# A change to a kernel

A Trainium2 kernel in Tile for eight cores. Each change is traced through the code before it is run; then its result is given, and at the end why.

## The inputs

From the reference program:

~~~python
D_MODEL = 1024
BATCH = 1
SEQ = 512
DEPTH = 2
GRID_W = 64
CTX_LEN = 256
EPS = 1e-6
D_LRU = 384
LRU_BLOCKS = 6
LRU_BLOCK_DIM = D_LRU // LRU_BLOCKS
LRU_CONV = 4
LRU_C = 8.0
MLA_HEADS = 6
MLA_NOPE = 64
MLA_ROPE = 32
MLA_V = 64
MLA_Q_RANK = 384
MLA_KV_RANK = 256
MLA_SCALE = (MLA_NOPE + MLA_ROPE) ** -0.5
ROPE_PAIRS = MLA_ROPE // 4
ROPE_THETA = 10000.0
ATTN_BLOCK = 128
D_HY = 256
HY_CONV = 3
HY_ORDER = 2
HY_BANDS = 8
HY_EMB = 1 + 2 * HY_BANDS
HY_FFN = 64
D_MIX = D_LRU + MLA_HEADS * MLA_V + D_HY
D_IN = 2 * D_LRU + MLA_Q_RANK + MLA_KV_RANK + MLA_ROPE + 3 * D_HY
IN_SPLITS = [D_LRU, 2 * D_LRU, 2 * D_LRU + MLA_Q_RANK,
             2 * D_LRU + MLA_Q_RANK + MLA_KV_RANK,
             2 * D_LRU + MLA_Q_RANK + MLA_KV_RANK + MLA_ROPE]
PEER_HEADS = 8
PEER_NKEYS = 128
PEER_EXPERTS = PEER_NKEYS * PEER_NKEYS
PEER_DQ = 256
PEER_TOPK = 16
PEER_BLOCK = 128
kernel_name = "hybrid_rglru_mla_hyena_peer_prefix_dit"
F32 = jnp.float32
~~~

The reference program's inputs, by name, type and shape, before any split over the cores:

~~~text
x: bfloat16 [1, 512, 1024]
c: bfloat16 [1, 1024]
ctx: bfloat16 [1, 256, 1024]
c_ctx: bfloat16 [1024]
w_mod: bfloat16 [2, 1024, 6144]
b_mod: bfloat16 [2, 6144]
norm1_g: bfloat16 [2, 1024]
norm2_g: bfloat16 [2, 1024]
w_in: bfloat16 [2, 1024, 2208]
w_out: bfloat16 [2, 1024, 1024]
lru_conv_w: bfloat16 [2, 4, 384]
lru_conv_b: bfloat16 [2, 384]
lru_wr: bfloat16 [2, 2, 6, 64, 64]
lru_br: bfloat16 [2, 2, 384]
lru_wi: bfloat16 [2, 2, 6, 64, 64]
lru_bi: bfloat16 [2, 2, 384]
lru_lambda: bfloat16 [2, 2, 384]
mla_q_norm_g: bfloat16 [2, 384]
mla_wqb: bfloat16 [2, 384, 576]
mla_kv_norm_g: bfloat16 [2, 256]
mla_wkvb: bfloat16 [2, 256, 768]
hy_conv_w: bfloat16 [2, 3, 768]
hy_conv_b: bfloat16 [2, 768]
hy_f_w1: bfloat16 [2, 17, 64]
hy_f_b1: bfloat16 [2, 64]
hy_f_w2: bfloat16 [2, 64, 64]
hy_f_b2: bfloat16 [2, 64]
hy_f_w3: bfloat16 [2, 64, 1024]
hy_f_freq: bfloat16 [2, 64]
hy_decay: bfloat16 [2, 4, 256]
hy_skip: bfloat16 [2, 2, 256]
peer_wq: bfloat16 [2, 1024, 2048]
peer_keys: bfloat16 [2, 2, 128, 128]
peer_u: bfloat16 [2, 16384, 1024]
peer_v: bfloat16 [2, 16384, 1024]
final_g: bfloat16 [1024]
~~~

## The kernel

This version passes the check below. Parts that the changes do not touch are left out, as marked.

~~~python
import math
import ml_dtypes
import numpy as np
import concourse.bass as bass
import concourse.tile as tile
from concourse import mybir
BF = mybir.dt.bfloat16
FH = mybir.dt.float16
F32 = mybir.dt.float32
U32 = mybir.dt.uint32
ALU = mybir.AluOpType
ACT = mybir.ActivationFunctionType
AX = mybir.AxisListType
GROUPS = [list(range(8))]
CORES = ("core_a", "core_b", "hbm")
EPS = 1e-6
MLA_SCALE = 96.0 ** -0.5
TWO_PI = 2.0 * math.pi
def dbg(name, ap):
    pass
def input_shard_spec():
    return {
        "x": (None, CORES, None),
        "ctx": (None, CORES, None),
        "w_mod": (None, None, CORES),
        "b_mod": (None, CORES),
        "peer_u": (None, CORES, None),
        "peer_v": (None, CORES, None),
    }
# ... lines 30 to 36 left out
    fwd = np.concatenate([re, im], axis=1)
# ... lines 38 to 43 left out
    fwd = fwd.reshape(4, 128, 1024).transpose(1, 0, 2).reshape(128, 4096)
    inv = inv.reshape(8, 128, 512).transpose(1, 0, 2).reshape(128, 4096)
    return fwd.astype(np.float16), inv.astype(np.float16)
def _zfeat():
    cols = []
    for L in (512, 256):
        t = np.arange(L, dtype=np.float32) / np.float32(L)
        bands = np.linspace(1e-4, 7, 8, dtype=np.float32)
        w = np.float32(2 * math.pi) * t[:, None] * bands[None, :]
        cols.append(np.concatenate([t[:, None], np.cos(w), np.sin(w)], axis=1).T)
    return np.concatenate(cols, axis=1).astype(np.float32)
def _trow():
    return np.concatenate([np.arange(L, dtype=np.float32) / L for L in (512, 256)])
def _rope():
    inv = 10000.0 ** (-np.arange(8, dtype=np.float32) / 8)
    out = np.zeros((8, 96, 2, 32), np.float32)
    out[:, :, 0, :] = 1.0
    for r in range(8):
        for j in range(64):
            ar, ac = r * inv, j * inv
            out[r, j, 0] = np.concatenate([np.cos(ar), np.cos(ar), np.cos(ac), np.cos(ac)])
            out[r, j, 1] = np.concatenate([-np.sin(ar), np.sin(ar), -np.sin(ac), np.sin(ac)])
    return out
def exchange(tc, items):
    nc = tc.nc
    with tc.collective(
        replica_groups=GROUPS, shared_outs=[o for o, _, _ in items], sems=1
    ) as cc:
        sem = cc.sems[0]
        inc = 0
        for out, in_, kind in items:
            if kind == "ag":
                inc += cc.remote_dma_broadcast_einops(
                    out, in_, remote_sem=sem, repeat="R p f -> S p R f"
                )
            else:
                inc += cc.remote_dma_broadcast_einops(
                    out, in_, remote_sem=sem, rearrange="R p S f -> S p R f"
                )
        cc.wait_inc(sem, inc, acquire=[o for o, _, _ in items])
CAND = [16 // (a + 1) for a in range(16)]
def kernel(tc, ins, outs):
    nc = tc.nc
    V, S, T, G = nc.vector, nc.scalar, nc.tensor, nc.gpsimd
    D = nc.sync
# ... lines 89 to 93 left out
    ):
        def keep(shape, dt, name):
            return kp.tile(shape, dt, name=name)
        def work(shape, dt, name, tag=None, bufs=1):
            return wp.tile(shape, dt, name=name, tag=tag or name, bufs=bufs)
        def sm(dt=F32, n=512):
            return pp.tile([128, n], dt, name="sm", tag="sm", bufs=4)
        def bg():
            return pp.tile([128, 2, 512], F32, name="bg", tag="bg", bufs=2)
# ... lines 103 to 115 left out
        c_iota = nc.inline_tensor(
            np.tile(np.arange(128), (128, 1)).astype(np.float16), name="c_iota"
# ... lines 118 to 124 left out
        c_code = nc.inline_tensor(np.tile(code, (128, 1)).astype(np.int32), name="c_code")
        cin = keep([128, 2, 8], BF, "cin")
        D.dma_start(out=cin[:, 0, :], in_=ins["c"][0, :].rearrange("(p k) -> p k", p=128))
        D.dma_start(out=cin[:, 1, :], in_=ins["c_ctx"][:].rearrange("(p k) -> p k", p=128))
        wmod = []
        wmod2 = work([128, 2, 8, 768], BF, "wmod2", tag="act")
# ... lines 131 to 136 left out
        S.dma_start(out=xin[0:64, :], in_=ins["x"][0])
        S.dma_start(out=xin[64:96, :], in_=ins["ctx"][0])
        idf = keep([128, 128], F32, "idf")
        S.dma_start(out=idf[:], in_=c_id[:])
        ident = keep([128, 128], BF, "ident")
        V.tensor_copy(out=ident[:], in_=idf[:])
        idh = keep([128, 128], FH, "idh")
        V.tensor_copy(out=idh[:], in_=idf[:])
        R = {}
# ... lines 146 to 149 left out
            def __init__(self, n, which):
                self.st = work([n, 128], BF, f"st{which}")
                V.memset(self.st[:], 0.0)
                self.n, self.which, self.row = n, which, 0
            def add(self, name, n, src, cols=128, at=0, advance=True, shape=None, eng=None):
                dst = self.st[self.row : self.row + n, at : at + cols]
                if shape is not None:
                    dst = dst.rearrange("r (a b) -> r a b", a=shape)
                (eng or D).dma_start(out=dst, in_=src)
                R[name] = (self.which, self.row)
                if advance:
                    self.row += n
            def done(self):
                assert self.row == self.n
                p = sm(BF, 1024)
                T.transpose(p[:, 0 : self.n], self.st[:], ident[0 : self.n, 0 : self.n])
                V.tensor_copy(out=vecs[self.which][:], in_=p[:, 0 : self.n])
        def vr(name, i, n):
            w, r = R[name]
            return vecs[w][:, r + i : r + i + n]
        def vc(name, i=0, p0=0, p1=128):
            w, r = R[name]
            return vecs[w][p0:p1, r + i : r + i + 1]
        def filter_vectors():
            rc = Rows(10, 2)
            rc.add("fb1", 2, ins["hy_f_b1"][:, :], cols=64, eng=G)
            rc.add("ffr", 2, ins["hy_f_freq"][:, :], cols=64, eng=G)
            rc.add("fb2", 2, ins["hy_f_b2"][:, :], cols=64, eng=G)
            rc.add("dec", 2, ins["hy_decay"][:, :, h32], shape=4)
            R["skip"] = (2, rc.row)
            D.dma_start(
                out=rc.st[rc.row : rc.row + 2, :].rearrange("r (o d c) -> r o d c", o=2, d=2)[:, :, 0, :],
                in_=ins["hy_skip"][:, :, h32],
            )
            rc.row += 2
            rc.done()
        def late_vectors():
            rb = Rows(40, 1)
            rb.add("fg", 8, ins["final_g"].rearrange("(j p) -> j p", p=128), eng=G)
            rb.add("qg", 6, ins["mla_q_norm_g"].rearrange("l (j p) -> (l j) p", p=128), eng=G)
            rb.add("kvg", 4, ins["mla_kv_norm_g"].rearrange("l (j p) -> (l j) p", p=128), eng=G)
            rb.add("lcw", 8, ins["lru_conv_w"][:, :, b64].rearrange("l j c -> (l j) c"), cols=64)
            rb.add("lcb", 2, ins["lru_conv_b"][:, b64], cols=64, advance=False)
            rb.add("lcb", 2, ins["lru_conv_b"][:, b64], cols=64, at=64)
            for nm, key in (("br", "lru_br"), ("bi", "lru_bi"), ("lam", "lru_lambda")):
                rb.add(nm, 2, ins[key][:, :, b64], shape=2)
            rb.add("hcw", 6, ins["hy_conv_w"].rearrange("l j (g c) -> (l j) g c", g=3)[:, :, h32], cols=96, shape=3)
            rb.done()
        ones = keep([128, 128], BF, "ones")
        V.memset(ones[:], 1.0)
        sel = keep([128, 128], FH, "sel")
        iota = keep([128, 128], FH, "iota")
        iox = keep([128, 128, 12], FH, "iox")
        codes = keep([128, 178], U32, "codes")
# ... lines 204 to 215 left out
        V.memset(lp[:], 0.0)
        kvTs = keep([128, 5, 96], BF, "kvTs")
        V.memset(kvTs[:], 0.0)
        V.memset(kvTs[96:97, 4, 0:64], -1e30)
        ra = Rows(44, 0)
        ra.add("b_mod", 12, ins["b_mod"].rearrange("l (j p) -> (l j) p", p=128), eng=S)
        ra.add("n1g", 16, ins["norm1_g"].rearrange("l (j p) -> (l j) p", p=128), eng=S)
        ra.add("n2g", 16, ins["norm2_g"].rearrange("l (j p) -> (l j) p", p=128), eng=S)
        ra.done()
        sil = keep([128, 4, 8], BF, "sil")
        cf = keep([128, 2, 8], F32, "cf")
        th0 = keep([128, 2, 8], F32, "th0")
        S.activation(th0[:], cin[:], ACT.Tanh, scale=0.5)
        V.scalar_tensor_tensor(out=cf[:], in0=th0[:], scalar=1.0, in1=cin[:], op0=ALU.add, op1=ALU.mult)
        V.tensor_scalar(out=cf[:], in0=cf[:], scalar1=0.5, scalar2=None, op0=ALU.mult)
        V.tensor_copy(out=sil[:, 0:2, :], in_=cf[:])
        V.tensor_tensor(out=sil[:, 2:4, :], in0=cf[:], in1=sil[:, 0:2, :], op=ALU.subtract)
        mods = {}
        def modulation(l):
            mp = sm()
            for j in range(6):
                for k in range(8):
                    T.matmul(mp[:, j * 4 : j * 4 + 4], wmod[l][:, k, j * 128 : (j + 1) * 128],
                             sil[:, :, k], start=(k == 0), stop=(k == 7))
            mpv = mp[:, 0:24].rearrange("p (j s r) -> p j s r", j=6, s=2)
            ml = keep([128, 6, 2], F32, f"ml{l}")
            V.tensor_tensor(
                out=ml[:], in0=mpv[:, :, 0, :],
                in1=vr("b_mod", 6 * l, 6).unsqueeze(2).to_broadcast([128, 6, 2]),
                op=ALU.add)
            V.tensor_tensor(out=ml[:], in0=ml[:], in1=mpv[:, :, 1, :], op=ALU.add)
            mg = keep([128, 8, 12], F32, f"mg{l}")
            exchange(tc, [(mg[:], ml[:].rearrange("p j r -> p (j r)"), "ag")])
            mv = mg[:].rearrange("p R (j r) -> p (R j) r", r=2)
            ac = keep([128, 2, 8, 2], F32, f"ac{l}")
            for n, (kind, gname) in enumerate(((1, "n1g"), (4, "n2g"))):
                gc = vr(gname, 8 * l, 8).unsqueeze(2).to_broadcast([128, 8, 2])
                V.scalar_tensor_tensor(out=ac[:, n], in0=mv[:, kind * 8 : kind * 8 + 8, :], scalar=1.0,
                                       in1=gc, op0=ALU.add, op1=ALU.mult)
            mods[l] = (mv, ac)
        def rsqrt_cols(out_ap, in_ap, scale):
            p = in_ap.shape[0]
            S.activation(out_ap, in_ap, ACT.Sqrt, scale=scale, bias=epsc[0:p, :])
            V.reciprocal(out=out_ap, in_=out_ap)
        def norm_mod(l, n, T_, name):
# ... lines 261 to 273 left out
            for a, b, ty in segs:
                A = ac[:, n, :, ty : ty + 1].to_broadcast([128, 8, b - a])
                B = mv[:, 24 * n : 24 * n + 8, ty : ty + 1].to_broadcast([128, 8, b - a])
# ... lines 277 to 279 left out
        def add_gated(l, kind, ps_ap, c0, c1, ta, tb):
            mv, _ = mods[l]
            for a, b, ty in ((0, 64, 0), (64, 96, 1)):
                a, b = max(a, ta), min(b, tb)
                if a >= b:
                    continue
                gt = mv[:, kind * 8 + c0 : kind * 8 + c1, ty : ty + 1].to_broadcast([128, c1 - c0, b - a])
                tmp = work([128, c1 - c0, b - a], F32, f"ag{ty}", tag=f"ag{ty}", bufs=2)
                V.tensor_tensor(out=tmp[:], in0=ps_ap[:, :, a - ta : b - ta], in1=gt, op=ALU.mult)
                V.tensor_tensor(out=xT[:, c0:c1, a:b], in0=xT[:, c0:c1, a:b], in1=tmp[:], op=ALU.add)
        def load_mla(l, W):
            w_in = ins["w_in"][l]
            wi3 = w_in.rearrange("(k p) n -> p k n", p=128)
            W["mla"] = []
            for n in range(2):
                wm = work([128, 4, 672], BF, f"w_mla{n}", tag=("gsA", "gsB")[n])
                D.dma_start(out=wm[:], in_=wi3[:, 4 * n : 4 * n + 4, 768:1440])
                W["mla"].append(wm)
        def load_own(l, W, dep=None):
            wi3 = ins["w_in"][l].rearrange("(k p) n -> p k n", p=128)
            W["own"] = work([128, 8, 224], BF, "w_own", tag="wqB")
            if dep is not None:
                hold(W["own"][0:1, 0, 0:224:32], dep)
            D.dma_start(out=W["own"][:, :, 0:64], in_=wi3[:, :, b64])
            D.dma_start(out=W["own"][:, :, 64:128], in_=wi3[:, :, bass.ds(blk * 64 + 384, 64)])
            for g in range(3):
                D.dma_start(out=W["own"][:, :, 128 + 32 * g : 160 + 32 * g],
                            in_=wi3[:, :, bass.ds(pid * 32 + 1440 + 256 * g, 32)])
        def load_q(l, W, dep=None):
# ... lines 309 to 317 left out
            for c in range(2):
                for hh in range(2):
                    tp = sm(BF, 1024)
                    for h3 in range(3):
                        h = hh * 3 + h3
                        T.transpose(tp[:, h3 * 128 : h3 * 128 + 128], W["kvb"][:, c, h * 128 : h * 128 + 128], ident[:])
                    for half in range(2):
                        V.tensor_copy(
                            out=W["kT"][64 * half : 64 * half + 64, hh * 3 : hh * 3 + 3, c * 128 : c * 128 + 128],
                            in_=tp[0:64, 0:384].rearrange("p (h c) -> p h c", h=3))
        def load_rest(l, W):
            W["g"] = work([64, 2, 2, 64], BF, "w_g")
            for n, key in enumerate(("lru_wr", "lru_wi")):
                D.dma_start(out=W["g"][:, n], in_=ins[key][l, :, bass.ds(blk, 1)].rearrange("d o i e -> i (d o) e"))
            W["hd"] = work([97, 3, 96], BF, "w_hd")
            V.memset(W["hd"][:], 0.0)
            D.dma_start(out=W["hd"][96:97, 1, :].rearrange("p (g c) -> p g c", g=3),
                        in_=ins["hy_conv_b"][l : l + 1].rearrange("o (g c) -> o g c", g=3)[:, :, h32])
            for j in range(3):
                V.tensor_scalar(out=W["hd"][0:96, j, :], in0=idf[0:96, 0:96], scalar1=vc("hcw", 3 * l + j, 0, 96),
                                scalar2=None, op0=ALU.mult)
            W["ld"] = work([64, 4, 128], BF, "w_ld")
            for j in range(4):
                for h in range(2):
                    V.tensor_scalar(out=W["ld"][:, j, 64 * h : 64 * h + 64], in0=idf[0:64, 0:64],
                                    scalar1=vc("lcw", 4 * l + j, 0, 64), scalar2=None, op0=ALU.mult)
            sp = work([128, 8], F32, "sp")
            lam = vc("lam", l)
            V.tensor_scalar(out=sp[:, 0:1], in0=lam, scalar1=-1.0, scalar2=0.0, op0=ALU.mult, op1=ALU.max)
            V.scalar_tensor_tensor(out=sp[:, 1:2], in0=sp[:, 0:1], scalar=2.0, in1=lam, op0=ALU.mult, op1=ALU.add)
            S.activation(sp[:, 1:2], sp[:, 1:2], ACT.Exp, scale=-1.0)
            V.tensor_scalar(out=sp[:, 2:3], in0=sp[:, 1:2], scalar1=1.0, scalar2=None, op0=ALU.add)
            S.activation(sp[:, 3:4], sp[:, 2:3], ACT.Ln)
            V.tensor_scalar(out=sp[:, 4:5], in0=sp[:, 2:3], scalar1=-1.0, scalar2=1e-30, op0=ALU.add, op1=ALU.max)
            V.reciprocal(out=sp[:, 4:5], in_=sp[:, 4:5])
            V.tensor_tensor(out=sp[:, 3:4], in0=sp[:, 3:4], in1=sp[:, 4:5], op=ALU.mult)
            V.tensor_tensor(out=sp[:, 3:4], in0=sp[:, 3:4], in1=sp[:, 1:2], op=ALU.mult)
            V.tensor_scalar(out=sp[:, 5:6], in0=sp[:, 1:2], scalar1=-0.5, scalar2=1.0, op0=ALU.mult, op1=ALU.add)
            V.tensor_tensor(out=sp[:, 5:6], in0=sp[:, 5:6], in1=sp[:, 1:2], op=ALU.mult)
            V.tensor_tensor(out=sp[:, 3:4], in0=sp[:, 3:4], in1=sp[:, 5:6], op=ALU.max)
            V.tensor_tensor(out=sp[:, 3:4], in0=sp[:, 3:4], in1=sp[:, 0:1], op=ALU.add)
            W["s"] = work([128, 4], F32, "w_s")
            V.tensor_scalar(out=W["s"][:, 0:1], in0=sp[:, 3:4], scalar1=-4.0, scalar2=None, op0=ALU.mult)
            V.tensor_scalar(out=W["s"][:, 1:2], in0=sp[:, 3:4], scalar1=-8.0, scalar2=None, op0=ALU.mult)
            V.tensor_scalar(out=W["s"][:, 2:3], in0=vc("br", l), scalar1=0.5, scalar2=None, op0=ALU.mult)
            V.tensor_scalar(out=W["s"][:, 3:4], in0=vc("bi", l), scalar1=0.5, scalar2=None, op0=ALU.mult)
        def load_wo(l, W):
            W["o"] = work([128, 11, 1024], BF, "w_o", tag="act")
            w_out = ins["w_out"][l]
            G.memset(W["o"][64:128, 6:8, :], 0.0)
            D.dma_start(out=W["o"][32:64, 0:8, :], in_=w_out[768:1024].rearrange("(s p) n -> p s n", p=32))
            D.dma_start(out=W["o"][64:128, 0:6, :], in_=w_out[0:384].rearrange("(s p) n -> p s n", p=64))
            D.dma_start(out=W["o"][0:32, 0:8, :], in_=w_out[768:1024].rearrange("(s p) n -> p s n", p=32))
            D.dma_start(out=W["o"][:, 8:11, :], in_=w_out[384:768].rearrange("(s p) n -> p s n", p=128))
        def load_dft(dep=None):
            fwd = work([128, 4, 1024], FH, "fwd", tag="A8")
            if dep is not None:
                hold(fwd[0:1, 0, 0:1], dep)
            D.dma_start(out=fwd[:].rearrange("p a b -> p (a b)"), in_=c_fwd[:])
            inv = work([128, 8, 512], FH, "inv", tag="B8")
            if dep is not None:
                hold(inv[0:1, 0, 0:1], dep)
            D.dma_start(out=inv[:].rearrange("p a b -> p (a b)"), in_=c_inv[:])
            return fwd, inv
        def sin_layer(l, ps, bias, nm):
            arg = work([64, 2, 384], F32, "sarg", tag="m3c")
            V.tensor_scalar(out=arg[:], in0=ps[0:64, :, 0:384], scalar1=bias, scalar2=vc("ffr", l, 0, 64),
                            op0=ALU.add, op1=ALU.mult)
            kk = work([64, 2, 384], F32, "skk", tag="m3d")
            MAGIC = 12582912.0
# ... lines 388 to 392 left out
            S.activation(hh[:], arg[:], ACT.Sin)
            return hh
        def filter_load(l):
            w1f = work([17, 64], BF, "hw1")
            G.dma_start(out=w1f[:], in_=ins["hy_f_w1"][l])
            w1 = work([17, 64], F32, "hw1f")
            V.tensor_copy(out=w1[:], in_=w1f[:])
            w2 = work([64, 64], BF, "hw2")
            G.dma_start(out=w2[:], in_=ins["hy_f_w2"][l])
            w3 = work([64, 4, 32], BF, "hw3")
            D.dma_start(out=w3[:], in_=ins["hy_f_w3"][l].rearrange("i (g c) -> i g c", g=4)[:, :, h32])
            z = work([17, 768], F32, "hz", tag="m3e")
            G.dma_start(out=z[:], in_=c_z[:])
            trow = work([128, 768], F32, "htr", tag="m3a")
            G.dma_start(out=trow[:], in_=c_t[0:1, :].partition_broadcast(128))
            return w1, w2, w3, z, trow
        def filter_taps(l, w1, w2, w3, z, trow):
            p1 = bg()
            for n in range(2):
                T.matmul(p1[0:64, n, 0:384], w1[:], z[:, n * 384 : n * 384 + 384], start=True, stop=True)
            h1 = sin_layer(l, p1, vc("fb1", l, 0, 64), "a")
            p2 = bg()
            for n in range(2):
                T.matmul(p2[0:64, n, 0:384], w2[:], h1[:, n, :], start=True, stop=True)
            h2 = sin_layer(l, p2, vc("fb2", l, 0, 64), "b")
            p3 = bg()
            for n in range(2):
                T.matmul(p3[:, n, 0:384], w3[:].rearrange("i g c -> i (g c)"), h2[:, n, :], start=True, stop=True)
            nd = work([128, 1], F32, "hnd")
            V.tensor_scalar(out=nd[:], in0=vc("dec", l), scalar1=-1.0, scalar2=None, op0=ALU.mult)
            kT = work([128, 768], F32, "hk", tag="m3b")
            S.activation(trow[:], trow[:], ACT.Exp, scale=nd[:])
            V.tensor_tensor(out=kT[:].rearrange("p (a b) -> p a b", a=2), in0=p3[:, :, 0:384],
                            in1=trow[:].rearrange("p (a b) -> p a b", a=2), op=ALU.mult)
            ss = work([128, 2], F32, "hss")
            for n, (a, b) in enumerate(((0, 512), (512, 768))):
                S.activation(trow[:, a:b], kT[:, a:b], ACT.Square, accum_out=ss[:, n : n + 1])
            rsqrt_cols(ss[:], ss[:], 1.0)
            kh = work([128, 768], FH, "hkh", tag="mjunk")
            for n, (a, b) in enumerate(((0, 512), (512, 768))):
                V.tensor_scalar(out=kT[:, a:b], in0=kT[:, a:b], scalar1=ss[:, n : n + 1], scalar2=None, op0=ALU.mult)
                for o in range(2):
                    V.memset(kT[64 * o + 32 : 64 * o + 64, a : a + 1], 0.0)
                V.tensor_tensor(out=kT[:, a : a + 1], in0=kT[:, a : a + 1], in1=vc("skip", l), op=ALU.add)
            V.tensor_copy(out=kh[:], in_=kT[:])
            return kh
        def hyena_spectra(l, kh, fwd):
            pm = work([128, 2, 6, 2, 32], FH, "hpm", tag="unB")
            for t2 in range(2):
                tp = sm(FH, 1024)
                for t in range(3):
                    tt = t2 * 3 + t
                    T.transpose(tp[:, t * 128 : t * 128 + 128], kh[:, tt * 128 : tt * 128 + 128], idh[:])
                kt = work([128, 3, 2, 2, 32], F32, "hkt", tag="unA")
                V.tensor_copy(out=kt[:].rearrange("p a b c d -> p (a b c d)"), in_=tp[:, 0:384])
                for n, op in enumerate((ALU.add, ALU.subtract)):
                    V.tensor_tensor(out=pm[:, n, t2 * 3 : t2 * 3 + 3], in0=kt[:, :, :, 0, :], in1=kt[:, :, :, 1, :], op=op)
            KA = work([128, 4, 2, 2, 32], F32, f"hKA{l}")
            KB = work([128, 4, 2, 2, 32], F32, f"hKB{l}")
            KN = work([1, 2, 2, 32], F32, f"hKN{l}")
            kp_ = bg()
            for half in range(2):
                for c in range(4):
                    o4 = kp_[:, half, c * 128 : c * 128 + 128].rearrange("p (s w) -> p s w", s=2)
                    for kk in range(4):
                        fc = fwd[:, kk, half * 512 + c * 128 : half * 512 + c * 128 + 128]
                        if kk < 2:
                            rhs = pm[:, half, kk : kk + 5 : 4].rearrange("p s o w -> p s (o w)")
                            T.matmul(o4, fc, rhs, start=(kk == 0), stop=False, skip_group_check=True)
                        else:
                            rhs = pm[:, half, kk].rearrange("p o w -> p (o w)")
                            T.matmul(o4[:, 0, :], fc, rhs, start=False, stop=(kk == 3), skip_group_check=True)
            nyq = sm()
            for kk in range(4):
                if kk < 2:
                    rhs = pm[:, 0, kk : kk + 5 : 4].rearrange("p s o w -> p s (o w)")
                    T.matmul(nyq[0:1, 0:128].rearrange("p (s w) -> p s w", s=2), fwd[:, kk, 512:513], rhs,
                             start=(kk == 0), stop=False, skip_group_check=True)
                else:
                    rhs = pm[:, 0, kk].rearrange("p o w -> p (o w)")
                    T.matmul(nyq[0:1, 0:64], fwd[:, kk, 512:513], rhs, start=False, stop=(kk == 3), skip_group_check=True)
            fl = "p c s o w -> p (c s o w)"
            sc = 1.0 / 32.0
            V.tensor_scalar(out=KA[:].rearrange(fl), in0=kp_[:, 0, :], scalar1=sc, scalar2=None, op0=ALU.mult)
            V.tensor_scalar(out=KB[:].rearrange(fl), in0=kp_[:, 1, :], scalar1=sc, scalar2=None, op0=ALU.mult)
            V.tensor_scalar(out=KN[:].rearrange("p s o w -> p (s o w)"), in0=nyq[0:1, 0:128], scalar1=sc, scalar2=None, op0=ALU.mult)
            V.memset(KB[0:1, 0:1].rearrange(fl), 0.0)
            return KA, KB, KN
        def lru_load(l, pl, need_ctx):
            S.activation(lp[:, 2:514], pl[0:64, 0, :], ACT.Copy)
            V.tensor_copy(out=lp[:, 517:773], in_=pl[0:64, 1, 0:256])
            gl = work([128, 768], F32, "gl", tag="m3a")
            S.activation(gl[64:128, 256:768], pl[64:128, 0, :], ACT.Gelu_apprx_tanh)
            if need_ctx:
                S.activation(gl[64:128, 0:256], pl[64:128, 1, 0:256], ACT.Gelu_apprx_tanh)
            return gl
        def lru_stage(l, W, gl, need_ctx):
            xcb = work([128, 768], FH, "xcb")
            for c0, n, src in ((256, 512, 0), (0, 256, 515)):
                cv = sm()
                for j in range(4):
                    T.matmul(cv[:, 0:n], W["ld"][:, j, :], lp[:, src + j : src + j + n], start=(j == 0), stop=(j == 3))
                V.tensor_scalar(out=xcb[:, c0 : c0 + n], in0=cv[:, 0:n], scalar1=vc("lcb", l), scalar2=None, op0=ALU.add)
            tg = []
            for n in range(2):
                tt = work([128, 768], F32, f"tg{n}", tag=("m3b", "m3c")[n])
                for hf in range(2):
                    gp = sm()
                    T.matmul(gp[:, 0:384], W["g"][:, n].rearrange("i d e -> i (d e)"),
                             xcb[0:64, hf * 384 : hf * 384 + 384], start=True, stop=True)
                    S.activation(tt[:, hf * 384 : hf * 384 + 384], gp[:, 0:384], ACT.Tanh, scale=0.5,
                                 bias=W["s"][:, 2 + n : 3 + n])
                tg.append(tt)
            tr, ti = tg
            V.scalar_tensor_tensor(out=ti[:], in0=ti[:], scalar=1.0, in1=xcb[:], op0=ALU.add, op1=ALU.mult)
            a = work([128, 768], F32, "la", tag="m3d")
            th = work([128, 768], F32, "lth", tag="m3e")
            S.activation(th[:], tr[:], ACT.Tanh, scale=W["s"][:, 0:1], bias=W["s"][:, 0:1])
            S.activation(a[:], tr[:], ACT.Exp, scale=W["s"][:, 0:1], bias=W["s"][:, 0:1])
            S.activation(tr[:], tr[:], ACT.Exp, scale=W["s"][:, 1:2], bias=W["s"][:, 1:2])
            V.scalar_tensor_tensor(out=th[:], in0=tr[:], scalar=1.0, in1=th[:], op0=ALU.add, op1=ALU.mult)
            S.activation(th[:], th[:], ACT.Sqrt, scale=-0.25)
            V.tensor_tensor(out=th[:], in0=th[:], in1=ti[:], op=ALU.mult)
            h = work([128, 768], FH, "lh")
            V.tensor_tensor_scan(out=h[0:64, :], data0=a[0:64, :], data1=th[0:64, :], initial=0.0, op0=ALU.mult, op1=ALU.add)
            V.tensor_tensor_scan(out=h[64:128, 255::-1], data0=a[64:128, 255::-1], data1=th[64:128, 255::-1],
                                 initial=0.0, op0=ALU.mult, op1=ALU.add)
            V.tensor_tensor_scan(out=h[64:128, 767:255:-1], data0=a[64:128, 767:255:-1], data1=th[64:128, 767:255:-1],
                                 initial=h[64:128, 0:1], op0=ALU.mult, op1=ALU.add)
            return h
        def lru_finish(h, gl, need_ctx):
            for c0, n, t0 in ((256, 512, 0), (0, 256, 64))[: 2 if need_ctx else 1]:
                hs = sm()
                T.matmul(hs[:, 0:n], sel[:], h[:, c0 : c0 + n], start=True, stop=True)
                V.tensor_tensor(out=yT[64:128, :, t0 : t0 + n // 8], in0=hs[64:128, 0:n].rearrange("p (s t) -> p s t", s=8),
                                in1=gl[64:128, c0 : c0 + n].rearrange("p (s t) -> p s t", s=8), op=ALU.mult)
        def hyena_load(ph, need_ctx):
            S.activation(hxp[0:96, 1:513], ph[0:96, 0, :], ACT.Copy)
            if need_ctx:
                V.tensor_copy(out=hxp[0:96, 515:771], in_=ph[0:96, 1, 0:256])
        def hyena_stage(l, W, KA, KB, KN, fwd, inv, need_ctx):
            NS = 2 if need_ctx else 1
# ... lines 535 to 546 left out
            def x2_part():
                for n, (w, src) in enumerate(((512, 0), (256, 514))[:NS]):
                    x2 = sm()
                    for j in range(3):
                        T.matmul(x2[32 * n : 32 * n + 32, 0:w], W["hd"][:, j, 64:96], hxp[:, src + j : src + j + w],
                                 start=(j == 0), stop=(j == 2))
                    S.activation(x2s[32 * n : 32 * n + 32, 0:w], x2[32 * n : 32 * n + 32, 0:w], ACT.Copy)
            W_ = 32 * NS
            def spectrum(zt, o):
# ... lines 556 to 566 left out
                Y = work([128, 8, NS, 32], FH, "sY")
# ... lines 568 to 602 left out
        def rope_apply(out_ap, x_ap, n, T_, nm):
            C = rope[0:T_, 0, :].unsqueeze(1).to_broadcast([T_, n, 32])
            t1 = work([96, n, 32], F32, f"rt{nm}")
            V.tensor_tensor(out=t1[0:T_], in0=x_ap, in1=C, op=ALU.mult)
            t2 = work([96, n, 2, 2, 8], F32, f"ru{nm}")
            xv = x_ap.rearrange("p n (a h d) -> p n a h d", a=2, h=2)
            Sv = rope[0:T_, 1, :].rearrange("p (a h d) -> p a h d", a=2, h=2)
            for ax in range(2):
                for hf in range(2):
                    V.tensor_tensor(out=t2[0:T_, :, ax, hf], in0=xv[:, :, ax, 1 - hf],
                                    in1=Sv[:, ax, hf].unsqueeze(1).to_broadcast([T_, n, 8]), op=ALU.mult)
            V.tensor_tensor(out=out_ap, in0=t1[0:T_], in1=t2[0:T_].rearrange("p n a h d -> p n (a h d)"), op=ALU.add)
        xT = keep([128, 8, 96], F32, "xT")
        xtp = sm(BF, 1024)
        for c in range(8):
            T.transpose(xtp[:, c * 96 : (c + 1) * 96], xin[:, c * 128 : (c + 1) * 128], ident[0:96, 0:96])
        V.tensor_copy(out=xT[:].rearrange("p c t -> p (c t)"), in_=xtp[:, 0:768])
        modulation(0)
        Wn = {}
        load_mla(0, Wn)
        def hold(tile_ap, dep_ap):
            V.tensor_copy(out=tile_ap, in_=dep_ap)
        for l in range(2):
            need_ctx = l == 0
            TO = 96 if need_ctx else 64
            W = Wn
            h = norm_mod(l, 0, 96, "n1")
            if l == 0:
# ... lines 631 to 636 left out
            hb = work([128, 2, 8, 96], BF, "hb")
            S.activation(hb[:, 0], h[:], ACT.Copy)
            V.tensor_tensor(out=hb[:, 1], in0=h[:], in1=hb[:, 0], op=ALU.subtract)
            hg = work([128, 8, 8, 96], FH, "hg")
            exchange(tc, [(hg[:].rearrange("p r c t -> p r (c t)"), hh[:].rearrange("p c t -> p (c t)"), "ag")])
            if l == 0:
                late_vectors()
                filter_vectors()
                fl0 = filter_load(0)
            up = bg()
            for n, (a, b) in enumerate(((0, 384), (384, 672))):
                for k in range(8):
                    for hl in range(2):
                        T.matmul(up[0:96, n, 0 : b - a], hb[:, hl, k, :], W["mla"][k // 4][:, k % 4, a:b],
                                 start=(k == 0 and hl == 0), stop=(k == 7 and hl == 1))
            ss = work([96, 2], F32, "mss")
            junk = work([96, 384], F32, "mjunk")
            S.activation(junk[:], up[0:96, 0, 0:384], ACT.Square, accum_out=ss[:, 0:1])
            S.activation(junk[:, 0:256], up[0:96, 1, 0:256], ACT.Square, accum_out=ss[:, 1:2])
            V.tensor_scalar(out=ss[:, 0:1], in0=ss[:, 0:1], scalar1=256.0 / 384.0, scalar2=None, op0=ALU.mult)
            rsqrt_cols(ss[:], ss[:], 1.0 / 256)
            if l == 0:
                fwd_n, inv_n = load_dft(ss[0:1, 0:1])
                G.dma_start(out=sel[:], in_=c_sel[:])
                G.dma_start(out=iota[:], in_=c_iota[:])
                hold(iox[0:1, 0, 0:1], ss[0:1, 0:1])
                G.dma_start(out=iox[:], in_=c_iox[:])
                G.dma_start(out=codes[:], in_=c_code[:].bitcast(U32))
            fwd, inv = fwd_n, inv_n
            ckn = work([96, 288], F32, "ckn")
            V.tensor_scalar(out=ckn[:, 0:256], in0=up[0:96, 1, 0:256], scalar1=ss[:, 1:2], scalar2=None, op0=ALU.mult)
            krr = work([96, 1, 32], F32, "krr")
            V.tensor_copy(out=krr[:, 0, :], in_=up[0:96, 1, 256:288])
            rope_apply(ckn[:, 256:288].unsqueeze(1), krr[:], 1, 96, "k")
            cn = work([96, 256], FH, "cn")
            V.tensor_copy(out=cn[:], in_=ckn[:, 0:256])
            cqn = work([96, 384], F32, "cqn", tag="sq")
            V.tensor_scalar(out=cqn[:], in0=up[0:96, 0, 0:384], scalar1=ss[:, 0:1], scalar2=None, op0=ALU.mult)
            tk = sm()
            for c in range(2):
                T.transpose(tk[:, c * 96 : c * 96 + 96], ckn[:, c * 128 : c * 128 + 128], idf[0:96, 0:96])
            T.transpose(tk[0:32, 192:288], ckn[:, 256:288], idf[0:96, 0:96])
            S.activation(kvTs[:, 0:2, :], tk[:, 0:192].rearrange("p (c t) -> p c t", c=2), ACT.Copy)
            V.tensor_tensor(out=kvTs[:, 2:4, :], in0=tk[:, 0:192].rearrange("p (c t) -> p c t", c=2),
                            in1=kvTs[:, 0:2, :], op=ALU.subtract)
            S.activation(kvTs[0:32, 4, :], tk[0:32, 192:288], ACT.Copy)
            S.activation(kvTs[32:64, 4, :], tk[0:32, 192:288], ACT.Copy)
            V.tensor_tensor(out=kvTs[64:96, 4, :], in0=tk[0:32, 192:288], in1=kvTs[0:32, 4, :], op=ALU.subtract)
            kvT = work([128, 8, 5, 96], BF, "kvT", tag="D8")
            kvn = work([96, 8, 256], FH, "kvn", tag="gsB")
            exchange(tc, [
                (kvT[:].rearrange("p r c t -> p r (c t)"), kvTs[:].rearrange("p c t -> p (c t)"), "ag"),
                (kvn[:], cn[:], "ag"),
            ])
            if l == 0:
                kh0 = filter_taps(0, *fl0)
            tq = sm()
            for c in range(3):
                T.transpose(tq[:, c * 96 : c * 96 + 96], cqn[:, c * 128 : c * 128 + 128], idf[0:96, 0:96])
            cqT = work([128, 2, 3, 96], BF, "cqT")
            for c in range(3):
                S.activation(cqT[:, 0, c], tq[:, c * 96 : c * 96 + 96], ACT.Copy, scale=vc("qg", 3 * l + c))
                V.scalar_tensor_tensor(out=cqT[:, 1, c], in0=tq[:, c * 96 : c * 96 + 96], scalar=vc("qg", 3 * l + c),
                                       in1=cqT[:, 0, c], op0=ALU.mult, op1=ALU.subtract)
            qp = bg()
            for n in range(2):
                for k in range(3):
# ... lines 704 to 706 left out
            qf = work([96, 6, 96], F32, "qf")
            S.activation(qf[0:TO].rearrange("p (n h) d -> p n (h d)", n=2), qp[0:TO, :, 0:288], ACT.Copy)
            pj = []
            for a, b in ((0, 128), (128, 224)):
# ... lines 711 to 729 left out
            for n in range(2):
# ... lines 731 to 736 left out
                V.tensor_tensor(out=qnT[64:128, hs, 0:TO], in0=tv[0:64], in1=qnT[0:64, hs, 0:TO], op=ALU.subtract)
                S.activation(qrT[64:96, hs, 0:TO], tv[64:96], ACT.Copy)
                S.activation(qrT[0:32, hs, 0:TO], tv[64:96], ACT.Copy)
                V.tensor_tensor(out=qrT[32:64, hs, 0:TO], in0=tv[64:96], in1=qrT[64:96, hs, 0:TO], op=ALU.subtract)
            qaT = work([128, 2, 2, 6, 96], BF, "qaT", tag="gsA")
            for c in range(2):
                qa = bg()
                for h6 in range(6):
                    T.matmul(qa[:, h6 // 3, (h6 % 3) * 96 : (h6 % 3) * 96 + TO], W["kT"][:, h6, c * 128 : c * 128 + 128],
                             qnT[:, h6, 0:TO], start=True, stop=True)
                for n in range(2):
                    qv = qa[:, n, 0:288].rearrange("p (h t) -> p h t", h=3)[:, :, 0:TO]
                    hs = slice(n * 3, n * 3 + 3)
                    S.activation(qaT[:, 0, c, hs, 0:TO], qv, ACT.Copy, scale=vc("kvg", 2 * l + c))
                    V.scalar_tensor_tensor(out=qaT[:, 1, c, hs, 0:TO], in0=qv, scalar=vc("kvg", 2 * l + c),
                                           in1=qaT[:, 0, c, hs, 0:TO], op0=ALU.mult, op1=ALU.subtract)
            if l == 0:
                load_rest(0, W)
            hl_ = lru_stage(l, W, gl, need_ctx)
            if l == 0:
                spectra = [hyena_spectra(0, kh0, fwd)]
            PT = work([96, 8, 6, 96], FH, "PT", tag="C9")
            def head(h6):
                sp_ = bg()
                for hf in range(2):
                    rs = slice(hf * 4, hf * 4 + 4)
                    o = sp_[0:TO, hf, 0:384].rearrange("p (r t) -> p r t", r=4)
                    first = True
                    for c in range(2):
                        for qi, ki in ((0, 0), (1, 0), (0, 2)):
                            T.matmul(o, qaT[:, qi, c, h6, 0:TO], kvT[:, rs, ki + c, :], start=first, stop=False)
                            first = False
                    T.matmul(o, qrT[:, h6, 0:TO], kvT[0:97, rs, 4, :], start=False, stop=True)
                mx = work([96, 3], F32, "mx", bufs=2)
                V.tensor_reduce(out=mx[0:TO, 0:1], in_=sp_[0:TO, :, 0:384], axis=AX.XY, op=ALU.max)
                V.tensor_scalar(out=mx[0:TO, 0:1], in0=mx[0:TO, 0:1], scalar1=-MLA_SCALE, scalar2=None, op0=ALU.mult)
                Ph = work([96, 768], FH, "Ph", bufs=2)
                S.activation(Ph[0:TO].rearrange("p (a b) -> p a b", a=2), sp_[0:TO, :, 0:384], ACT.Exp, scale=MLA_SCALE, bias=mx[0:TO, 0:1], accum_out=mx[0:TO, 1:2])
                V.reciprocal(out=mx[0:TO, 2:3], in_=mx[0:TO, 1:2])
                V.tensor_scalar(out=Ph[0:TO], in0=Ph[0:TO], scalar1=mx[0:TO, 2:3], scalar2=None, op0=ALU.mult)
                tp = sm(FH, 1024)
                for r in range(8):
                    T.transpose(tp[0:96, r * 96 : r * 96 + TO], Ph[0:TO, r * 96 : r * 96 + 96], idh[0:TO, 0:TO])
                V.tensor_copy(out=PT[:, :, h6, 0:TO], in_=tp[0:96, 0:768].rearrange("p (r t) -> p r t", r=8)[:, :, 0:TO])
            hy = hyena_stage(l, W, *spectra[l], fwd, inv, need_ctx)
            next(hy)
            head(0)
            next(hy)
            head(1)
            next(hy)
            head(2)
            for _ in hy:
                pass
            lru_finish(hl_, gl, need_ctx)
            yG = work([128, 8, 96], FH, "yG")
            exchange(tc, [(yG[:], yT[:], "a2a")])
            load_wo(l, W)
            for h6 in range(3, 6):
                head(h6)
            if l == 0:
                D.dma_start(out=wmod2[:, 1], in_=ins["w_mod"][1].rearrange("(p k) n -> p k n", p=128))
                modulation(1)
            olT = work([128, 2, 6, 96], FH, "olT", tag="qf")
            for c in range(2):
                op_ = bg()
                for n in range(2):
                    o = op_[:, n, 0:288].rearrange("p (h t) -> p h t", h=3)[:, :, 0:TO]
                    for r in range(8):
                        T.matmul(o, kvn[:, r, c * 128 : c * 128 + 128], PT[:, r, n * 3 : n * 3 + 3, 0:TO], start=(r == 0), stop=(r == 7))
                    S.activation(olT[:, c, n * 3 : n * 3 + 3, 0:TO], o, ACT.Copy, scale=vc("kvg", 2 * l + c))
            ybT = work([128, 3, 96], FH, "ybT")
            yp = sm()
            for h6 in range(6):
                o = yp[64 * (h6 % 2) : 64 * (h6 % 2) + 64, (h6 // 2) * 96 : (h6 // 2) * 96 + TO]
                for c in range(2):
                    T.matmul(o, W["kvb"][:, c, h6 * 128 + 64 : h6 * 128 + 128], olT[:, c, h6, 0:TO], start=(c == 0), stop=(c == 1))
            V.tensor_copy(out=ybT[:, :, 0:TO], in_=yp[:, 0:288].rearrange("p (h t) -> p h t", h=3)[:, :, 0:TO])
            dbg(f"ybT{l}", ybT[:, :, 0:TO])
            wqs = []
            wq3 = ins["peer_wq"][l].rearrange("(k p) n -> p k n", p=128)
            for n in range(2):
                w2_ = work([128, 8, 512], BF, "wq2", tag="vt", bufs=2)
                D.dma_start(out=w2_[:], in_=wq3[:, :, n * 512 : n * 512 + 512])
                wqs += [w2_[:, :, 0:256], w2_[:, :, 256:512]]
            for h8 in range(4, 8):
                w1_ = work([128, 8, 256], BF, "wq", tag=("wqA", "wqB", "wqC")[h8 % 3])
                D.dma_start(out=w1_[:], in_=wq3[:, :, h8 * 256 : h8 * 256 + 256])
                wqs.append(w1_[:])
            xo = bg()
            for c in range(8):
                o = xo[:, c // 4, (c % 4) * 96 : (c % 4) * 96 + TO]
# ... lines 828 to 835 left out
            h2h = work([128, 8, TO], FH, "hh")
            V.tensor_copy(out=h2h[:], in_=h[:])
            h2g = work([128, 8, 8, TO], FH, "hg")
            exchange(tc, [(h2g[:].rearrange("p r c t -> p r (c t)"), h2h[:].rearrange("p c t -> p (c t)"), "ag")])
            kyT = work([128, 2, 128], BF, "kyT")
            kyn = work([128, 2, 128], BF, "kyn")
            D.dma_start(out=kyn[:], in_=ins["peer_keys"][l].rearrange("h k d -> k h d"))
            tp = sm(BF, 1024)
            for n in range(2):
                T.transpose(tp[:, n * 128 : n * 128 + 128], kyn[:, n, :], ident[:])
            V.tensor_copy(out=kyT[:].rearrange("p a b -> p (a b)"), in_=tp[:, 0:256])
            NH = 4 * TO
            act = work([128, 16, 8, TO], FH, "act")
            u_next = [0]
            u_ready = {}
            def u_prep(i):
                un = work([128, 1024], BF, "un", tag=("unA", "unB")[i % 2])
                D.dma_start(out=un[:], in_=ins["peer_u"][l, i * 128 : i * 128 + 128, :])
                tpu = sm(BF, 1024)
                for k in range(8):
                    T.transpose(tpu[:, k * 128 : k * 128 + 128], un[:, k * 128 : k * 128 + 128], ident[:])
                uT_ = work([128, 8, 128], BF, "uTt", tag=("uA", "uB")[i % 2])
                S.activation(uT_[:].rearrange("p k e -> p (k e)"), tpu[:], ACT.Copy)
                u_ready[i] = uT_
            def u_steps(count):
# ... lines 861 to 956 left out
            TQ = TO // 4
            Gr = []
            for qd in range(4):
                gsn = work([128, 8, 16, TQ], FH, "gsn", tag=("gsA", "gsB")[qd % 2])
                gsv = gsn[:].rearrange("p s i t -> p (s i) t")
                CH = 12 if TQ == 24 else 8
# ... lines 963 to 968 left out
                    def row(n):
                        return igT[:, n, t0 : t0 + CH].unsqueeze(1).to_broadcast([128, 128, CH])
# ... lines 971 to 985 left out
            def gate(qd):
                for i0 in (0, 8):
                    aq = act[:, i0 : i0 + 8, :, qd * TQ : qd * TQ + TQ].rearrange("p i r t -> p r i t")
                    V.tensor_tensor(out=aq, in0=aq, in1=Gr[qd][:, :, i0 : i0 + 8], op=ALU.mult)
            for qd in range(4):
                gate(qd)
            TH = TO // 2
            pending = []
            popr = work([128, 4, 1536], FH, "popr", tag="hg")
            def reduce_piece():
                cs, t0, t1, pr = pending.pop(0)
                n, w = len(cs), t1 - t0
                rp = sm()
                for r in range(8):
                    T.matmul(rp[:, 0 : n * w], idh[:], pr[:, r].rearrange("p c t -> p (c t)"), start=(r == 0), stop=(r == 7))
                add_gated(l, 5, rp[:, 0 : n * w].rearrange("p (c t) -> p c t", c=n), cs[0], cs[0] + n, t0, t1)
# ... lines 1002 to 1047 left out
        D.dma_start(out=out[0].rearrange("(r t) d -> t r d", r=8), in_=fg[:])
~~~

## The check

Each version is built for the chip and then run in the instruction-level simulator with its race detector on. The run must end, and the outputs must be finite and agree with the reference within bounds. A version can fail by a data race, a semaphore race, a deadlock, NaN or inf, wrong values, a read of memory that it has not written, or a refusal by the build. The simulator fills memory that was never written with NaN and refuses most reads of bytes that still belong to an earlier tile. Tile gives a tile its slot at its first write; tiles of one tag take their slots in the order in which the code first writes them, while other ready work may be reordered; a deadlock over slots is found when the kernel is built.

## Change 1, to the kernel above

~~~diff
--- before.py
+++ after.py
@@ -222,6 +222,8 @@
         ra.add("n1g", 16, ins["norm1_g"].rearrange("l (j p) -> (l j) p", p=128), eng=S)
         ra.add("n2g", 16, ins["norm2_g"].rearrange("l (j p) -> (l j) p", p=128), eng=S)
         ra.done()
+        def hold(tile_ap, dep_ap):
+            V.tensor_copy(out=tile_ap, in_=dep_ap)
         sil = keep([128, 4, 8], BF, "sil")
         cf = keep([128, 2, 8], F32, "cf")
         th0 = keep([128, 2, 8], F32, "th0")
@@ -330,16 +332,16 @@
             for n, key in enumerate(("lru_wr", "lru_wi")):
                 D.dma_start(out=W["g"][:, n], in_=ins[key][l, :, bass.ds(blk, 1)].rearrange("d o i e -> i (d o) e"))
             W["hd"] = work([97, 3, 96], BF, "w_hd")
-            V.memset(W["hd"][:], 0.0)
+            G.memset(W["hd"][:], 0.0)
             D.dma_start(out=W["hd"][96:97, 1, :].rearrange("p (g c) -> p g c", g=3),
                         in_=ins["hy_conv_b"][l : l + 1].rearrange("o (g c) -> o g c", g=3)[:, :, h32])
             for j in range(3):
-                V.tensor_scalar(out=W["hd"][0:96, j, :], in0=idf[0:96, 0:96], scalar1=vc("hcw", 3 * l + j, 0, 96),
+                G.tensor_scalar(out=W["hd"][0:96, j, :], in0=idf[0:96, 0:96], scalar1=vc("hcw", 3 * l + j, 0, 96),
                                 scalar2=None, op0=ALU.mult)
             W["ld"] = work([64, 4, 128], BF, "w_ld")
             for j in range(4):
                 for h in range(2):
-                    V.tensor_scalar(out=W["ld"][:, j, 64 * h : 64 * h + 64], in0=idf[0:64, 0:64],
+                    G.tensor_scalar(out=W["ld"][:, j, 64 * h : 64 * h + 64], in0=idf[0:64, 0:64],
                                     scalar1=vc("lcw", 4 * l + j, 0, 64), scalar2=None, op0=ALU.mult)
             sp = work([128, 8], F32, "sp")
             lam = vc("lam", l)
@@ -396,7 +398,7 @@
             w1f = work([17, 64], BF, "hw1")
             G.dma_start(out=w1f[:], in_=ins["hy_f_w1"][l])
             w1 = work([17, 64], F32, "hw1f")
-            V.tensor_copy(out=w1[:], in_=w1f[:])
+            G.tensor_copy(out=w1[:], in_=w1f[:])
             w2 = work([64, 64], BF, "hw2")
             G.dma_start(out=w2[:], in_=ins["hy_f_w2"][l])
             w3 = work([64, 4, 32], BF, "hw3")
@@ -450,10 +452,10 @@
             KA = work([128, 4, 2, 2, 32], F32, f"hKA{l}")
             KB = work([128, 4, 2, 2, 32], F32, f"hKB{l}")
             KN = work([1, 2, 2, 32], F32, f"hKN{l}")
-            kp_ = bg()
+            kp_ = [sm(), sm()]
             for half in range(2):
                 for c in range(4):
-                    o4 = kp_[:, half, c * 128 : c * 128 + 128].rearrange("p (s w) -> p s w", s=2)
+                    o4 = kp_[half][:, c * 128 : c * 128 + 128].rearrange("p (s w) -> p s w", s=2)
                     for kk in range(4):
                         fc = fwd[:, kk, half * 512 + c * 128 : half * 512 + c * 128 + 128]
                         if kk < 2:
@@ -473,8 +475,8 @@
                     T.matmul(nyq[0:1, 0:64], fwd[:, kk, 512:513], rhs, start=False, stop=(kk == 3), skip_group_check=True)
             fl = "p c s o w -> p (c s o w)"
             sc = 1.0 / 32.0
-            V.tensor_scalar(out=KA[:].rearrange(fl), in0=kp_[:, 0, :], scalar1=sc, scalar2=None, op0=ALU.mult)
-            V.tensor_scalar(out=KB[:].rearrange(fl), in0=kp_[:, 1, :], scalar1=sc, scalar2=None, op0=ALU.mult)
+            V.tensor_scalar(out=KA[:].rearrange(fl), in0=kp_[0][:, :], scalar1=sc, scalar2=None, op0=ALU.mult)
+            V.tensor_scalar(out=KB[:].rearrange(fl), in0=kp_[1][:, :], scalar1=sc, scalar2=None, op0=ALU.mult)
             V.tensor_scalar(out=KN[:].rearrange("p s o w -> p (s o w)"), in0=nyq[0:1, 0:128], scalar1=sc, scalar2=None, op0=ALU.mult)
             V.memset(KB[0:1, 0:1].rearrange(fl), 0.0)
             return KA, KB, KN
@@ -617,11 +619,12 @@
         for c in range(8):
             T.transpose(xtp[:, c * 96 : (c + 1) * 96], xin[:, c * 128 : (c + 1) * 128], ident[0:96, 0:96])
         V.tensor_copy(out=xT[:].rearrange("p c t -> p (c t)"), in_=xtp[:, 0:768])
+        filter_vectors()
+        fl0 = filter_load(0)
         modulation(0)
         Wn = {}
         load_mla(0, Wn)
-        def hold(tile_ap, dep_ap):
-            V.tensor_copy(out=tile_ap, in_=dep_ap)
+        kh0 = filter_taps(0, *fl0)
         for l in range(2):
             need_ctx = l == 0
             TO = 96 if need_ctx else 64
@@ -641,8 +644,6 @@
             exchange(tc, [(hg[:].rearrange("p r c t -> p r (c t)"), hh[:].rearrange("p c t -> p (c t)"), "ag")])
             if l == 0:
                 late_vectors()
-                filter_vectors()
-                fl0 = filter_load(0)
             up = bg()
             for n, (a, b) in enumerate(((0, 384), (384, 672))):
                 for k in range(8):
@@ -650,17 +651,20 @@
                         T.matmul(up[0:96, n, 0 : b - a], hb[:, hl, k, :], W["mla"][k // 4][:, k % 4, a:b],
                                  start=(k == 0 and hl == 0), stop=(k == 7 and hl == 1))
             ss = work([96, 2], F32, "mss")
-            junk = work([96, 384], F32, "mjunk")
+            junk = work([96, 384], F32, "junk", tag="sq")
             S.activation(junk[:], up[0:96, 0, 0:384], ACT.Square, accum_out=ss[:, 0:1])
             S.activation(junk[:, 0:256], up[0:96, 1, 0:256], ACT.Square, accum_out=ss[:, 1:2])
             V.tensor_scalar(out=ss[:, 0:1], in0=ss[:, 0:1], scalar1=256.0 / 384.0, scalar2=None, op0=ALU.mult)
             rsqrt_cols(ss[:], ss[:], 1.0 / 256)
             if l == 0:
                 fwd_n, inv_n = load_dft(ss[0:1, 0:1])
+                hold(sel[0:1, 0:1], ss[0:1, 0:1])
                 G.dma_start(out=sel[:], in_=c_sel[:])
+                hold(iota[0:1, 0:1], ss[0:1, 0:1])
                 G.dma_start(out=iota[:], in_=c_iota[:])
                 hold(iox[0:1, 0, 0:1], ss[0:1, 0:1])
                 G.dma_start(out=iox[:], in_=c_iox[:])
+                hold(codes[0:1, 0:1], ss[0:1, 0:1])
                 G.dma_start(out=codes[:], in_=c_code[:].bitcast(U32))
             fwd, inv = fwd_n, inv_n
             ckn = work([96, 288], F32, "ckn")
@@ -689,7 +693,8 @@
                 (kvn[:], cn[:], "ag"),
             ])
             if l == 0:
-                kh0 = filter_taps(0, *fl0)
+                hold(wmod2[0:1, 1, 0, 0:1], kvTs[0:1, 0, 0:1])
+                D.dma_start(out=wmod2[:, 1], in_=ins["w_mod"][1].rearrange("(p k) n -> p k n", p=128))
             tq = sm()
             for c in range(3):
                 T.transpose(tq[:, c * 96 : c * 96 + 96], cqn[:, c * 128 : c * 128 + 128], idf[0:96, 0:96])
@@ -750,11 +755,6 @@
                     S.activation(qaT[:, 0, c, hs, 0:TO], qv, ACT.Copy, scale=vc("kvg", 2 * l + c))
                     V.scalar_tensor_tensor(out=qaT[:, 1, c, hs, 0:TO], in0=qv, scalar=vc("kvg", 2 * l + c),
                                            in1=qaT[:, 0, c, hs, 0:TO], op0=ALU.mult, op1=ALU.subtract)
-            if l == 0:
-                load_rest(0, W)
-            hl_ = lru_stage(l, W, gl, need_ctx)
-            if l == 0:
-                spectra = [hyena_spectra(0, kh0, fwd)]
             PT = work([96, 8, 6, 96], FH, "PT", tag="C9")
             def head(h6):
                 sp_ = bg()
@@ -777,25 +777,30 @@
                 tp = sm(FH, 1024)
                 for r in range(8):
                     T.transpose(tp[0:96, r * 96 : r * 96 + TO], Ph[0:TO, r * 96 : r * 96 + 96], idh[0:TO, 0:TO])
-                V.tensor_copy(out=PT[:, :, h6, 0:TO], in_=tp[0:96, 0:768].rearrange("p (r t) -> p r t", r=8)[:, :, 0:TO])
+                S.activation(PT[:, :, h6, 0:TO], tp[0:96, 0:768].rearrange("p (r t) -> p r t", r=8)[:, :, 0:TO], ACT.Copy)
+            if l == 0:
+                load_rest(0, W)
+            head(0)
+            hl_ = lru_stage(l, W, gl, need_ctx)
+            head(1)
+            if l == 0:
+                spectra = [hyena_spectra(0, kh0, fwd)]
             hy = hyena_stage(l, W, *spectra[l], fwd, inv, need_ctx)
             next(hy)
-            head(0)
+            head(2)
             next(hy)
-            head(1)
+            head(3)
             next(hy)
-            head(2)
             for _ in hy:
                 pass
             lru_finish(hl_, gl, need_ctx)
             yG = work([128, 8, 96], FH, "yG")
             exchange(tc, [(yG[:], yT[:], "a2a")])
+            if l == 0:
+                modulation(1)
             load_wo(l, W)
-            for h6 in range(3, 6):
+            for h6 in range(4, 6):
                 head(h6)
-            if l == 0:
-                D.dma_start(out=wmod2[:, 1], in_=ins["w_mod"][1].rearrange("(p k) n -> p k n", p=128))
-                modulation(1)
             olT = work([128, 2, 6, 96], FH, "olT", tag="qf")
             for c in range(2):
                 op_ = bg()
@@ -816,6 +821,7 @@
             wq3 = ins["peer_wq"][l].rearrange("(k p) n -> p k n", p=128)
             for n in range(2):
                 w2_ = work([128, 8, 512], BF, "wq2", tag="vt", bufs=2)
+                hold(w2_[0:1, 0, 0:1], qaT[0:1, 0, 0, 0, 0:1])
                 D.dma_start(out=w2_[:], in_=wq3[:, :, n * 512 : n * 512 + 512])
                 wqs += [w2_[:, :, 0:256], w2_[:, :, 256:512]]
             for h8 in range(4, 8):
@@ -839,6 +845,7 @@
             exchange(tc, [(h2g[:].rearrange("p r c t -> p r (c t)"), h2h[:].rearrange("p c t -> p (c t)"), "ag")])
             kyT = work([128, 2, 128], BF, "kyT")
             kyn = work([128, 2, 128], BF, "kyn")
+            hold(kyn[0:1, 0, 0:1], qaT[0:1, 0, 0, 0, 0:1])
             D.dma_start(out=kyn[:], in_=ins["peer_keys"][l].rearrange("h k d -> k h d"))
             tp = sm(BF, 1024)
             for n in range(2):
~~~

### Trace

1. The hunks, in order.
 - `hold` is defined before `sil` instead of after `load_mla`.
 - `load_rest`: the memset and the scalings of `w_hd` and `w_ld` go from V to G.
 - `filter_load`: the `w1` copy goes to G.
 - `hyena_spectra`: `kp_` becomes two `sm()` tiles instead of one `bg()`.
 - `filter_vectors`, `filter_load` and `filter_taps` move before the layer loop (tags st2, m3a–m3e, mjunk; `sm` and `bg` slots).
 - `junk` takes tag `sq` instead of `mjunk`.
 - Holds are added on `sel`, `iota`, `codes`.
 - The `wmod2[:, 1]` load moves up behind a hold; `modulation(1)` moves before `load_wo` (tag `act`).
 - Heads are reordered; the `PT` copy goes to S.
 - Holds are added on `w2_` and `kyn`, reading `qaT` (tag `gsA`).

2. Names. `load_dft` and `load_own` call `hold` inside the loop, after either definition. `filter_vectors` reads `h32`, `vecs`, `R`, `ident`; `filter_load` reads `c_z`, `c_t`. The `vecs`, `h32`, `c_z` and `c_t` definitions are left out, but the printed functions close over kernel-level names set before them. `ident` is written early by `V.tensor_copy(out=ident[:], in_=idf[:])`. `rsqrt_cols` in `filter_taps` needs `epsc`; its write is left out, and `norm_mod` is not shown.

3. Does G touch PSUM? `w_hd`, `w_ld`, `idf`, `w1f` and `w1` are SBUF tiles. The scalar `vc("hcw", ...)` comes from `vecs`, the destination of a copy out of PSUM; its allocation is left out. The Trainium skill's PSUM page bars GpSimd from PSUM, and no operand printed here lies there. Shapes: `w_hd[0:96, j, :]` is [96,96] against `idf[0:96, 0:96]`; `w_ld[:, j, 64*h : 64*h+64]` is [64,64] against `idf[0:64, 0:64]`, with h=1, j=3 ending at 128. All are in range.

4. Is the order on G kept? The memset writes 97 rows, then the DMA writes row 96 at j=1, and the scalings write rows 0–95 for j=0,1,2. The GPSIMD page warns that consecutive Pool instructions are not a barrier between cores. Here the memset and scaling of a given partition fall on the same core, and Tile tracks the write after write in any case. The DMA waits for the memset through the tile's history. Rows 96 of j=0 and 2 keep zero. `w1f` to `w1` is a DMA then a copy, tracked the same way. No stale byte results.

5. `kp_`. Each `sm()` is [128,512] F32, 2048 bytes, one bank. First trip, half 0, c=0, kk=0: columns 0–127 of bank one, start set. At kk=2,3 only columns 0–63 accumulate. At c=1 the start clears the whole bank's bits, but c=0 has finished, so its data remain. Last trip, half 1, c=3: columns 384–511 of the second tile. The evacuations read `kp_[0][:, :]`, [128,512], into `KA` flattened as 4·2·2·32 = 512. Every column read was written.
 Slots: the two `tp` tiles are done after their copies; kp0, kp1 and nyq occupy three of four. For the layer 0 call, `lru_stage` and `head(1)` precede with only short-lived `sm` tiles, so no slot cycle forms. The layer 1 call is left out, so what it holds beside these is not visible.

6. Early filter work. First writes on `sm`: `ra.done`, `xtp`, `rc.done`, `mp`: four tiles, each freed by V. `bg`: p1, p2, p3 in turn; p1 is read by `sin_layer` before p2 is needed, and p3 takes p1's slot. Neither waits on the collective in `modulation(0)`. Tags: `trow` m3a, `sarg` m3c, `skk` m3d, `hk` m3b, `z` m3e; `gl`, `tg0`, `tg1`, `la`, `lth` take them later in the code, after the last filter reads. `kh0` alone holds `mjunk` until `hyena_spectra(0, kh0, fwd)`.
 Is every byte of `vecs[2]` written first? `rc.st` is memset before the row DMAs, and `rc.done()` fills `vecs[2]` ahead of `filter_taps`. `late_vectors` still comes before `load_rest` and `lru_stage`, the readers of group 1.

7. `junk` on `sq`. It is [96,384] F32, 1536 bytes, as is `cqn`, so the tag does not grow from it. The first `cqn` write waits for both Square activations; these wait only for `up`. Could the slot hold a value still needed? The printed lines between `junk` and `cqn` use `up`, `ss`, `ckn`, `krr` and `cn`, among others, none on that tag. Closed by `cqn` being the next `sq` tile.

8. Holds on `sel`, `iota`, `codes`. Each writes one element of a keep tile, converted from positive `ss`, and the full DMA follows with a tracked write after write. Readers such as `T.matmul(hs[:, 0:n], sel[:], ...)` come later. `codes[0,0]` is overwritten by the table.

9. `wmod2`. The hold reads `kvTs[0:1, 0, 0:1]`, [1,1], written by the Copy activation, and writes `wmod2[0:1, 1, 0, 0:1]`, [1,1]. The DMA then replaces all of `[:, 1]`; `modulation(1)` reads it after. `kvTs` is also read by the exchange: two reads. Tag `act`: `w_o` first writes through `G.memset(W["o"][64:128, 6:8, :], 0.0)`, now after the last `wmod2` reader in the code. That order is acyclic. The collective sequence is identical on all cores: yG, then mg1.

10. Heads. `head(0)` needs `qaT`, `qrT`, `kvT`, all produced above it. `PT` takes C9 earlier, before `lru_stage`; no printed tile between uses C9, but the bodies of `hyena_stage` are partly left out. Calls cover 0,1,2,3, then 4,5: six heads. `next(hy)` is still called three times before the drain, with one head between yields. `h` from `lru_stage` lives until `lru_finish`.

11. `S.activation(PT[...], tp...)`: ScalarE reads PSUM of any dtype by the PSUM page, and writes SBUF fp16. Both sides are [96,8,TO], and at TO=64 each r*96 block has 64 written columns, exactly those read.

12. `qaT` holds. `qaT[0:1, 0, 0, 0, 0:1]` is [1,1], written for h6=0 at c=0. `w2_` and `kyn` get one element, then their DMAs. `qaT` stays on `gsA` until `kyn`'s hold; the printed next user `gsn` comes later, so no cycle. A `load_mla` for layer 1 is not visible.

13. Weighing. No step found a fault. The riskiest new access is the three simultaneous `sm` tiles in `hyena_spectra`, closed in layer 0 by `bufs=4`; next is the early claim on C9, where the deciding lines are partly unseen. The forecast is that the version builds, runs and agrees.

Verdict before the run: it passes the check (chance of passing: 77 in 100).

### Result

The version passed the check.

## Why change 1 passed

A near version deadlocked:

~~~text
concourse.bass_interp.DeadlockException: Deadlock detected!
Tile w_o_1110 (needed by I-1111, InstMemset from kernel.py::369) is waiting for a slot of tag 'act' of pool 'work' (bufs=1); all of that tag's slots are held by wmod2_108.
Tile w_hd_2816 (needed by I-2817, InstMemset from kernel.py::335) is waiting for a slot of tag 'w_hd' (without tag= or offset=, a tile's tag is its name) of pool 'work' (bufs=1); all of that tag's slots are held by w_hd_604.
Tile qrT_3157 (needed by I-3158, InstMemset from kernel.py::733) is waiting for a slot of tag 'qrT' (without tag= or offset=, a tile's tag is its name) of pool 'work' (bufs=1); all of that tag's slots are held by qrT_556.
[cut]
~~~

From that version to this one:

~~~diff
--- before.py
+++ after.py
@@ -652,5 +652,5 @@
                                  start=(k == 0 and hl == 0), stop=(k == 7 and hl == 1))
             ss = work([96, 2], F32, "mss")
-            junk = work([96, 384], F32, "mjunk")
+            junk = work([96, 384], F32, "junk", tag="sq")
             S.activation(junk[:], up[0:96, 0, 0:384], ACT.Square, accum_out=ss[:, 0:1])
             S.activation(junk[:, 0:256], up[0:96, 1, 0:256], ACT.Square, accum_out=ss[:, 1:2])
~~~

Moving `kh0 = filter_taps(0, *fl0)` ahead of the layer loop makes `kh`, on tag `mjunk` with one buffer, live from before the loop until `hyena_spectra(0, kh0, fwd)` has transposed it. Inside that span stands the layer-0 tile `junk`, and the line that keeps it safe is `junk = work([96, 384], F32, "junk", tag="sq")`.

The near version differs only in keeping `junk` on `mjunk`. Its first Square then waits for `kh0` to be released. The last reads of `kh0` are transposes into an `sm` tile. Tiles of one tag are first written in code order, and `tk` is an earlier `sm` tile. `tk` takes transposes of `ckn`, which is scaled by `ss[:, 1:2]`, and `ss` comes from the Squares that write `junk`. The loop is closed. The rule is the checker's stated slot order.

The printed message shows only waits on `act`, `w_hd` and `qrT`. They are downstream of this loop: the `wmod2` load that `w_o` waits behind is held by `kvTs`, which comes from `tk`, and the other two are layer-1 tiles waiting for layer-0 ones. No printed line names `mjunk`, and the message is cut; the one-line difference between the two versions is what shows it. In the kernel before the change `filter_taps` stood after the `junk` activations, so `junk` took `mjunk` first. With `sq`, the next printed tile is `cqn`, whose slot waits only for the finished Squares.

On a chip. No chip run of this version is shown, and a pass in the simulator leaves that open.

The trace in hindsight. The forecast was right, but no step named the risk that the near run exposes. Step 6 held the deciding fact, "`kh0` alone holds `mjunk` until `hyena_spectra(0, kh0, fwd)`", and step 7 looked only at what `junk` meets on `sq`, so the two were not joined into a cycle.

Step 7, "these wait only for `up`", is false: the Squares also write `junk`, so the first waits for a free `sq` slot, held before layer 1's `junk` by layer 0's `cqn` at least.

Step 2, "`norm_mod` is not shown", is false: its signature and some lines are printed.

Step 6, "the readers of group 1", is too narrow: the writes of `cqT` and `qaT` also read that group, through `qg` and `kvg`; they too come after `late_vectors`.

Step 9, "two reads", is short: the two subtractions into `kvTs` also read it, as `in1`.

Steps 2, 5, 9, 10 and 12 rested partly on left-out lines. The pass settles their doubts about `epsc`, `sm` slots, C9 and `gsA` for the build and simulator.

To carry over. When a tile's writer is moved earlier, list every tile of its tag first written before the tile's last reader, and check whether that reader, through the first-write order of other tags, depends on one of them.
